# Forward pass of adaLN-modulated S5, GLU, pooling and feed-forward layers

A Trainium2 kernel in Tile, and a series of changes to it. Each change is traced through the code, then its result is given.

`s5` runs the state-space layer, and between its steps `feed` multiplies tiles of the modulation weights `A["ada"]` by `cpad` on TensorE; `units` lists 80 such tiles, 16 for each of modules 0 to 4. `main` runs the GLU, the pooling and two feed-forward blocks: `ensure` loads weight pieces through `st` buffers, splits each into a float16 high and low part in `ring`, and TensorE sums three products into PSUM. Between pieces `some` advances the generator `gemv`, which loads one `ada` tile into `st[3]` in one step and adds it, scaled by `cpad`, to `gac` on VectorE in the next. After 16 tiles `gac` is summed over the partitions and a module of `mod` is written; `some` pays a credit for each load, `busy` is true between a load and its update, and `need` drives `gemv` until a module is complete. The framework derives the semaphores between engines and DMAs from the order in which the code issues its accesses to each tile.

## The inputs

The reference program's inputs, by name, type and shape:

~~~text
x: float32 [1, 256, 2048]
c: float32 [1, 2048]
ctx: float32 [1, 256, 2048]
c_ctx: float32 [2048]
ada_w: float32 [2, 2048, 12288]
ada_b: float32 [2, 12288]
norm_g: float32 [2, 4, 2048]
s5_lam_re: float32 [1, 2, 128, 64]
s5_lam_im: float32 [1, 2, 128, 64]
s5_log_step: float32 [1, 2, 128]
s5_b_re: float32 [1, 2, 128, 64, 16]
s5_b_im: float32 [1, 2, 128, 64, 16]
s5_c_re: float32 [1, 2, 128, 16, 64]
s5_c_im: float32 [1, 2, 128, 16, 64]
s5_d: float32 [1, 2048]
s5_glu_w: float32 [1, 2048, 4096]
pool_w: float32 [1, 4, 512, 512]
pool_scale: float32 [1, 2048]
ffn_up: float32 [2, 2048, 11264]
ffn_conv: float32 [2, 3, 11264]
ffn_conv_b: float32 [2, 11264]
ffn_down: float32 [2, 5632, 2048]
~~~

## The kernel

This version passes the check below. Parts that the changes do not touch are left out, as marked.

~~~python
import concourse.bass as bass
from concourse import mybir
F16 = mybir.dt.float16
F32 = mybir.dt.float32
I32 = mybir.dt.int32
AF = mybir.ActivationFunctionType
OP = mybir.AluOpType
PSUM = bass.MemoryType.PSUM
DRAM = bass.MemoryType.DRAM
P = 128
NT = 16
SEQ = 256
NG = 128
HG = 64
NFF = 44
WS = 128.0
EPS = 1e-6
MAGIC = 12582912.0
C_ID, C_BO, C_ON, C_MK, C_SEL, C_E = 0, 128, 256, 384, 400, 408
C_N = C_E + 1024
Q_AB, Q_NG, Q_CB, Q_PS, Q_D, Q_C = 0, 192, 320, 496, 512, 528
Q_N = Q_C + 32
class Net:
    def __init__(self, tc, A):
        self.tc, self.nc, self.A = tc, tc.nc, A
    def tt(self, out, a, b, op):
        self.nc.vector.tensor_tensor(out=out, in0=a, in1=b, op=op)
    def mul(self, out, a, b):
        self.tt(out, a, b, OP.mult)
    def add(self, out, a, b):
        self.tt(out, a, b, OP.add)
    def sub(self, out, a, b):
        self.tt(out, a, b, OP.subtract)
    def ts(self, out, a, s1, op0, s2=None, op1=None):
        if op1 is None:
            self.nc.vector.tensor_scalar(out, a, s1, None, op0)
        else:
            self.nc.vector.tensor_scalar(out, a, s1, s2, op0, op1)
    def stt(self, out, a, s, b, op0, op1):
        self.nc.vector.scalar_tensor_tensor(out, a, s, b, op0, op1)
    def act(self, out, a, f, scale=1.0, bias=0.0):
        if isinstance(bias, float) and bias == 0.0:
            self.nc.scalar.activation(out, a, f, scale=scale)
        else:
            self.nc.scalar.activation(out, a, f, bias=bias, scale=scale)
    def copy(self, out, a, scale=1.0):
        self.act(out, a, AF.Copy, scale)
    def mm(self, out, l, r, start, stop):
        self.nc.tensor.matmul(out, l, r, start=start, stop=stop)
    def rsqrt(self, y, a, t):
        yi = y.bitcast(I32)
        ti = t.bitcast(I32)
        self.ts(ti, a.bitcast(I32), 1, OP.logical_shift_right)
        self.ts(yi, ti, -1.0, OP.mult, 1597463007.0, OP.add)
        for _ in range(3):
            self.stt(t, y, -0.5, y, OP.mult, OP.mult)
            self.mul(t, t, a)
            self.stt(y, t, 1.5, y, OP.add, OP.mult)
    def exp(self, out, x, t1, t2):
# ... lines 60 to 79 left out
        yield 1
        self.stt(out, out, 1.0, x, OP.mult, OP.add)
        yield 1
        self.ts(out, out, 1.0, OP.add)
# ... lines 84 to 88 left out
    def sincos(self, sn, cs, x, j, z, u, v):
# ... lines 90 to 93 left out
        for c in (1.5703125, 4.837512969970703125e-4, 7.54978995489188216e-8):
            self.stt(x, j, -c, x, OP.mult, OP.add)
            yield 1
        self.mul(z, x, x)
# ... lines 98 to 119 left out
        yield 1
        self.stt(v, z, -0.5, v, OP.mult, OP.add)
        yield 1
        self.ts(v, v, 1.0, OP.add)
# ... lines 124 to 129 left out
        yield 1
        self.stt(j, x, -2.0, j, OP.mult, OP.add)
        yield 1
        self.ts(z, x, 0.5, OP.mult, -0.25, OP.add)
# ... lines 134 to 137 left out
        yield 1
        self.stt(x, z, -2.0, x, OP.mult, OP.add)
        yield 1
        self.ts(x, x, -2.0, OP.mult, 1.0, OP.add)
# ... lines 142 to 154 left out
        self.sub(cs, cs, u)
        yield 1
        self.mul(sn, sn, x)
        yield 1
        self.mul(cs, cs, x)
        yield 1
    PART = (
        [(m, c0, 512) for c0 in (0, 512) for m in range(2)]
        + [(m, 1024, 1024) for m in range(2)]
        + [(m, 0, 2048) for m in range(2, 12)]
    )
    def units(self):
        for i, (m, c0, n) in enumerate(self.PART[:9]):
            kn = 2048 // n
            for k in range(0, NT, kn):
                yield i, k, kn
    def feed(self, n=1):
        for _ in range(n):
            if self.todo:
                self.feed1()
    def feed1(self):
        self.finish()
        i, k0, kn = self.todo.pop(0)
        m, c0, n = self.PART[i]
        nq = n // 4
        w = self.st[self.unit % 3]
        self.nc.sync.dma_start(w, self.A["ada"][self.unit])
        w = w.rearrange("p (k n) -> p k n", k=kn)
        self.unit += 1
        if k0 == 0:
            self.gv = self.ps_gv.tile([P, nq], F32, tag="gv", name=f"gv{i}")
        for k in range(kn):
            for q in range(4):
                self.mm(
                    self.gv[32 * q : 32 * q + 32, :],
                    self.cpad[:, k0 + k, :],
                    w[:, k, q * nq : (q + 1) * nq],
                    k0 + k == 0,
                    k0 + k == NT - 1,
                )
        if k0 + kn == NT:
            self.full = i
    def finish(self):
        if self.full is None:
            return
        i = self.full
        self.full = None
        m, c0, n = self.PART[i]
        nq = n // 4
        nb = nq // 128
        rows = self.small.tile([P, nq], F32, tag="rows", name=f"rows{i}")
        self.copy(rows, self.gv)
        pc = self.ps_gc(f"gc{i}", nb)
        for b in range(nb):
            self.mm(pc[:, b, :], rows[:, b * 128 : (b + 1) * 128], self.con[:, C_SEL : C_SEL + 8], True, True)
        j0, nj = c0 // 128, n // 128
        ab = self.par[:, Q_AB + m * 16 + j0 : Q_AB + m * 16 + j0 + nj].rearrange("p (q b) -> p q b", q=4)
        pv = self.small.tile([P, 2, 4, nb], F32, tag="pcs", name=f"pcs{i}")
        self.copy(pv, pc.rearrange("p b (r q) -> p r q b", r=2))
        self.nc.gpsimd.tensor_tensor(
            out=self.mod[:, m, :, j0 : j0 + nj].rearrange("p r (q b) -> p r q b", q=4),
            in0=pv,
            in1=ab[:, None].to_broadcast([P, 2, 4, nb]),
            op=OP.add,
        )
    def run(self, dbg=None):
        tc, nc, A = self.tc, self.nc, self.A
        self.unit = 0
        self.full = None
        self.todo = list(self.units())
        with tc.tile_pool(name="const", bufs=1) as cp, tc.manual_schedule():
            self.con = cp.tile([P, C_E], F32, name="con")
            self.par = cp.tile([P, Q_N], F32, name="par")
            self.cpad = cp.tile([P, NT, 32], F32, name="cpad")
            self.mod = cp.tile([P, 12, 2, NT], F32, name="mod")
            self.Z = cp.tile([P, 4096], F32, name="Z")
            self.st = [cp.tile([P, 2048], F32, name=f"st{i}") for i in range(4)]
            self.G = cp.tile([P, 12288], F32, name="G")
            self.X = cp.tile([P, 4096], F32, name="X")
            self.Y = cp.tile([P, 4160], F32, name="Y")
            self.WH = cp.tile([P, 4096], F32, name="WH")
            self.WL = cp.tile([P, 4096], F32, name="WL")
# ... lines 237 to 239 left out
            self.one = cp.tile([P, 1], F32, name="one")
            nc.vector.memset(self.one, 1.0)
            nc.sync.dma_start(self.con, A["con"][:, :C_E])
            nc.sync.dma_start(self.par, A["par"])
            cc = self.par[:, Q_C : Q_C + 32].rearrange("p (k r) -> p k r", r=2)
            sg = cp.tile([P, NT, 2], F32, name="sg")
            self.act(sg, cc, AF.Sigmoid)
            nc.vector.memset(self.cpad, 0.0)
            self.mul(self.cpad[:, :, 0:2], sg, cc)
            self.ident = self.con[:, C_ID : C_ID + 128]
            self.ones = self.con[:, C_ON : C_ON + 128]
# ... lines 251 to 257 left out
    def s5(self, dbg):
        tc, nc, A = self.tc, self.nc, self.A
        con, par = self.con, self.par
        with tc.tile_pool(name="s5c", bufs=1) as cp, tc.tile_pool(name="tb", bufs=2) as tb, tc.tile_pool(
            name="small", bufs=1
        ) as self.small, tc.tile_pool(name="ps_gv", bufs=1, space=PSUM) as self.ps_gv, tc.tile_pool(
            name="s5y", bufs=1, space=PSUM
        ) as pp, tc.tile_pool(name="s5tr", bufs=2, space=PSUM) as ptr, tc.tile_pool(name="dr", bufs=1, space=DRAM) as dr:
            self.ps_gc = lambda nm, nb: pp.tile([P, nb, 8], F32, tag="gc", name=nm)
# ... lines 267 to 269 left out
            Z = [self.Z[:, i * 2048 : (i + 1) * 2048] for i in range(2)]
            U = self.Y.rearrange("p (g k) -> p g k", k=64)
            Bb = self.WH[:, 0:3072].rearrange("p (v x) -> p v x", v=3)
            TA = self.WH[:, 3072:4032].rearrange("p (k v g) -> p k v g", k=5, v=3)
            scr = dr.tile([16, P, 240], F32, name="scr")
            QX = cp.tile([P, 3, 8, HG], F32, name="QX")
            QY = self.st[3][:, 0:1536].rearrange("p (v s g) -> p v s g", v=3, s=8)
            QO = cp.tile([P, 3, 8, HG], F32, name="QO")
            ab = cp.tile([P, 2, NG], F32, name="ab")
            fr = cp.tile([P, 3, NG], F32, name="fr")
            rst = cp.tile([P, 2, 32], F32, name="rst")
            ck = cp.tile([P, 4, HG], F32, name="ck")
            gsc = cp.tile([P, 4, 4], F32, name="gsc")
# ... lines 283 to 296 left out
            def pos_lo(x):
                v = x.rearrange("p g (r j) -> p (g r) j", j=8)
                self.add(v, v, pos[:, 0:256][:, :, None].to_broadcast([P, 256, 8]))
            def pos_hi(x, tab):
                v = x.rearrange("p g (r j) -> p g r j", j=8)
                self.add(v, v, tab.rearrange("p (g x) -> p g x", g=64)[:, :, None, :].to_broadcast([P, 64, 4, 8]))
            def stats(x, v):
                st = ptr.tile([P, 16, 32], F32, tag="tr", name=f"st{v}")
                for h in range(2):
                    sq = e[4 + h].rearrange("p (g k) -> p g k", k=32)
                    self.act(sq, x[:, h * 64 : (h + 1) * 64], AF.Square)
                    for k in range(4):
                        self.mm(st, con[:, C_BO : C_BO + 128], sq[:, k * 16 : (k + 1) * 16], h == 0 and k == 0, h == 1 and k == 3)
                return st
            def stats2(st, v):
                a = self.small.tile([P, 32], F32, name=f"ra{v}")
                t = self.small.tile([P, 32], F32, name=f"rt{v}")
                nc.vector.tensor_reduce(a, st.rearrange("p g k -> p k g"), mybir.AxisListType.X, OP.add)
                self.ts(a, a, EPS, OP.add)
                self.rsqrt(rst[:, v], a, t)
            def rbc(v):
                return rst[:, v][:, None, :].to_broadcast([P, 64, 32])
            def do(*gens):
                gens = list(gens)
                while gens:
                    for g in list(gens):
                        if next(g, 0) == 0:
                            gens.remove(g)
            def all_(*gens):
                for g in gens:
                    yield from g
                    yield 1
# ... lines 329 to 377 left out
            def powers(h, pw):
                t = tb.tile([P, 2, 4, HG], F32, tag="t", name=f"pt{h}")
# ... lines 380 to 396 left out
            def q_b(QB, pw):
                for lo, s in ((0, 7), (64, 0)):
                    nc.gpsimd.memset(QB[lo : lo + 64, 0, s], 0.0)
                    nc.gpsimd.memset(QB[lo : lo + 64, 1:3, s], 1.0)
                self.copy(QB[0:64, :, 0:7], pw[0:64, 1:4, 6::-1])
                self.copy(QB[64:128, :, 1:8], pw[64:128, 1:4, 0:7])
            def q_o(pw):
                self.copy(QO[0:64], pw[0:64, 1:4])
                self.copy(QO[64:128], pw[64:128, 1:4, ::-1])
            def q_a(pw):
                self.copy(TA[:, 0, 0:2], pw[:, 0:2, 7])
                t = self.small.tile([P, 2, HG], F32, name="qat", tag="sc1")
                for k in range(5):
                    if k < 4:
                        re, im = TA[:, k, 0], TA[:, k, 1]
                        self.mul(t[:, 0], re, re)
                        self.mul(t[:, 1], im, im)
                        self.stt(TA[:, k + 1, 1], re, 2.0, im, OP.mult, OP.mult)
                        self.sub(TA[:, k + 1, 0], t[:, 0], t[:, 1])
                    self.ts(TA[:, k, 2], TA[:, k, 1], -1.0, OP.mult)
            def gsc4(q, r, l):
                return q[:, r, :, l : l + 8].rearrange("p s g -> p g s")[:, :, :, None].to_broadcast([P, 8, 8, 16])
            def c_load(h, b):
                t = self.small.tile([P, 2, 8, 16], F32, name=f"cb{h}_{b}", tag="cb", bufs=3)
                nc.gpsimd.dma_start(t, A["c"][h * 8 + b])
                self.cb[h, b] = t
            self.cb = {}
            def b_ops(h, b, QB, Bk, Bt):
# ... lines 425 to 427 left out
                Cz = self.small.tile([P, 4, 2, 2, 32], F32, name=f"Cz{h}_{b}", tag="Cz", bufs=2)
# ... lines 429 to 439 left out
                for r in range(2):
                    ps = ptr.tile([P, 8, 128], F32, tag="tr", name=f"pb{h}_{b}_{r}")
# ... lines 442 to 444 left out
                lg = ptr.tile([P, 2, 512], F32, tag="tr", name=f"lg{h}_{b}")
# ... lines 446 to 457 left out
                L = self.small.tile([P, 15, 16], F32, name=f"L{h}_{b}", tag="L", bufs=2)
                self.copy(L[:, 7:15].rearrange("p s c -> p (s c)"), lg[:, 1, 0:128])
                self.copy(L[:, 0:7].rearrange("p s c -> p (s c)"), lg[:, 0, 0:112])
                dm = self.small.tile([P, 2, 16], F32, name=f"dm{h}_{b}", tag="dm", bufs=2)
# ... lines 462 to 467 left out
            def s_unit(h, b, Bt):
                bt = Bt.rearrange("p (g r x) -> p g r x", g=8, r=2)
                for g in range(0, 8, 4):
                    G = b * 8 + g
                    ps = ptr.tile([P, 4, 2, 128], F32, tag="tr", name=f"pS{h}_{b}_{g}")
# ... lines 473 to 482 left out
            def tree(ga, gb):
                n, st = 16, 2
                ng = gb - ga
                for lev in range(5):
# ... lines 487 to 489 left out
                    A_ = TA[:, lev, 0, ga:gb][:, None, None, :].to_broadcast([P, n, 2, ng])
                    B_ = TA[:, lev, 1:3, ga:gb][:, None].to_broadcast([P, n, 2, ng])
                    t = [tb.tile([P, n, 2, ng], F32, tag="t", name=f"tr{self.nst}_{i}") for i in range(2)]
# ... lines 493 to 500 left out
            def scan(fill, hook):
                A_ = TA[:, 0, 0][:, None, :].to_broadcast([P, 2, HG])
                for k in range(31):
                    H = Sl[:, k]
                    t1 = self.small.tile([P, 2, HG], F32, name=f"sc1_{self.nst}", tag="sc1")
                    t2 = self.small.tile([P, 2, HG], F32, name=f"sc2_{self.nst}", tag="sc2")
# ... lines 507 to 513 left out
            def o_view(b):
                k = b % 3
                return self.G[:, k * 3072 : (k + 1) * 3072].rearrange("p (v g s c) -> p v g s c", v=3, g=8, s=8)
# ... lines 517 to 519 left out
            def c_ops(h, b):
                cb = self.cb.pop((h, b))
                cd = self.small.tile([P, 8, 16], F32, name=f"cd{h}_{b}", tag="cd", bufs=2)
                O = o_view(b)
                l = b * 8
                def k(r):
                    c = cd if r == 0 else cb[:, r - 1]
                    self.mul(O[:, r], c[:, :, None, :].to_broadcast([P, 8, 8, 16]), gsc4(QO, r, l))
# ... lines 528 to 535 left out
            def m_load(h, b):
                d = scr[h * 8 + b : h * 8 + b + 2].rearrange("u (g c) x -> c (u g) x", c=16)
                for s in range(8):
                    nc.scalar.dma_start(Mt[16 * s : 16 * s + 16], d[:, :, (7 - s) * 16 : (7 - s) * 16 + 128])
            def m_turn(h, b):
                ps = ptr.tile([P, 8, 128], F32, tag="tr", name=f"pm{h}_{b}")
                for g in range(8):
                    nc.tensor.transpose(ps[:, g], Mt[:, 8 * (b % 2) + g], self.ident)
                self.copy(Mm[b % 3], ps)
            def hist(b):
                Hs = Hm[b % 2]
                l = b * 8
                self.copy(Hs[0:64, :, 1:3], Sl[0:64, :, :, l : l + 8].rearrange("p k r g -> p g r k"))
                self.copy(Hs[64:128, :, 1:3], Sl[64:128, ::-1, :, l : l + 8].rearrange("p k r g -> p g r k"))
                nc.gpsimd.tensor_tensor(out=Hs[:, :, 0], in0=Hs[:, :, 1], in1=Hs[:, :, 2], op=OP.add)
# ... lines 551 to 562 left out
            def y_out(J, y):
                q = tb.tile([P, 8, 8, 16], F32, tag="t", name=f"gq{J}")
                z = tb.tile([P, 8, 8, 16], F32, tag="t", name=f"gz{J}")
# ... lines 566 to 574 left out
                ps = ptr.tile([P, 8, 4, 32], F32, tag="tr", name=f"pz{J}")
# ... lines 576 to 582 left out
            def columns(J, es):
                c = slice(4 * J, 4 * J + 4)
                for v in range(2):
                    self.stt(gsc[:, 2 * v], self.mod[:, 1, v, c], 1.0, par[:, Q_NG + 4 * J : Q_NG + 4 * J + 4], OP.add, OP.mult)
                    self.ts(gsc[:, 2 * v + 1], self.mod[:, 0, v, c], 0.0, OP.add)
                pk = ptr.tile([P, 8, 4, 4], F32, tag="tr", name=f"pk{J}")
                for g in range(8):
                    self.mm(pk[:, g], es[:, g], gsc, True, True)
                j = 32 * (J % 2)
                self.copy(ck[:, :, j : j + 32].rearrange("p v (g q) -> p v g q", g=8), pk.rearrange("p g v q -> p v g q"))
            def modulate(b0, b1):
                n = (b1 - b0) * 8
                for v in (0, 1):
                    sl = U[:, b0 * 8 : b1 * 8, 32 * (1 - v) : 32 * (1 - v) + 32]
                    self.mul(sl, sl, ck[:, 2 * v, b0 * 8 : b0 * 8 + n][:, :, None].to_broadcast([P, n, 32]))
                for v in (0, 1):
                    sl = U[:, b0 * 8 : b1 * 8, 32 * (1 - v) : 32 * (1 - v) + 32]
                    self.add(sl, sl, ck[:, 2 * v + 1, b0 * 8 : b0 * 8 + n][:, :, None].to_broadcast([P, n, 32]))
            def scaled(b0, b1):
                s = slice(b0 * 8, b1 * 8)
                self.mul(U[:, s, 32:64], xr[:, s], rst[:, 1][:, None, :].to_broadcast([P, (b1 - b0) * 8, 32]))
                self.mul(U[:, s, 0:32], cx[:, s], rst[:, 0][:, None, :].to_broadcast([P, (b1 - b0) * 8, 32]))
# ... lines 605 to 647 left out
            def inputs():
                self.mul(U[:, 0:HG, 0:32], rc, rbc(0))
                yield 1
                pos_hi(rx, tab)
                yield 1
                self.mul(rx, rx, rbc(1))
            es2 = tb.tile([P, 8, 128], F32, tag="t", name="es2")
            nc.gpsimd.dma_start(es2, A["con"][:, C_E:].rearrange("p (g x) -> p g x", g=8))
            def hook0(k):
                if k % 3:
                    self.feed(1)
                if k in (27, 30):
                    columns(2 + (k == 30), es2)
                if k == 8:
                    m_turn(0, 0)
                    m_turn(0, 1)
                    m_load(0, 2)
                if k == 28:
                    m_turn(0, 2)
# ... lines 667 to 670 left out
            def readout(h, extra):
# ... lines 672 to 675 left out
                for b in range(8):
                    if b % 4 == 0:
                        y = pp.tile([P, 1024], F32, tag="y", name=f"y{h}_{b}")
                    y_unit(b, y)
                    if b % 4 == 3:
                        out = y_out(2 * h + b // 4, y)
                        next(out)
                    if b + 2 < 8:
                        hist(b + 2)
# ... lines 685 to 697 left out
                    if b in (3, 5, 6):
                        next(out, None)
                    extra(b)
                return out
            def modulate1(j, lat):
                s, g = slice(32 * j, 32 * j + 32), [P, 32, 32]
                c = lambda v: ck[:, v, s][:, :, None].to_broadcast(g)
                if lat:
                    self.mul(rx[:, s], rx[:, s], c(0))
                    self.add(U[:, s, 32:64], rx[:, s], c(1))
                else:
                    self.mul(U[:, s, 0:32], U[:, s, 0:32], c(2))
                    self.add(U[:, s, 0:32], U[:, s, 0:32], c(3))
            Bk = [e[3], e[2]] * 4
            bm = [e[4], e[0], Z[1], e[5], e[4], Z[1], e[5], e[4]]
            def extra0(b):
                if b == 1:
                    modulate1(0, False)
                if b == 2:
                    modulate1(1, False)
                if b == 5:
                    q_o(pw)
                    q_a(pw)
                    modulate1(0, True)
                if b == 7:
                    b_ops(1, 0, QY, Bk[0], bm[0])
            out = readout(0, extra0)
            b_ops(1, 1, QY, Bk[1], bm[1])
            next(out)
            s_unit(1, 0, bm[0])
            next(out)
            modulate1(1, True)
            do(out)
            for b in range(1, 8):
# ... lines 732 to 743 left out
            def hook1(k):
                if k % 2:
                    self.feed(1)
                if k == 8:
                    m_turn(1, 0)
                    m_turn(1, 1)
                    m_load(1, 2)
                if k == 28:
                    m_turn(1, 2)
# ... lines 753 to 755 left out
            do(readout(1, lambda b: None))
            print("units", self.unit)
            self.feed(-self.unit % 16)
            self.finish()
    def main(self):
        tc, nc, A = self.tc, self.nc, self.A
        par, con = self.par, self.con
        with tc.tile_pool(name="m1", bufs=1) as mp, tc.tile_pool(name="tm", bufs=2) as tm, tc.tile_pool(
            name="mps", bufs=6, space=PSUM
        ) as mps, tc.tile_pool(name="mst", bufs=1, space=PSUM) as mst:
            x = self.X.rearrange("p (k t) -> p k t", t=SEQ)
            ym = self.Y[:, 0:4096].rearrange("p (k t) -> p k t", t=SEQ)
            ghi, glo = (self.G[:, i * 5632 : (i + 1) * 5632].bitcast(F16).rearrange("p (k t) -> p k t", t=SEQ) for i in range(2))
            acc = self.G[:, 11264:12288].rearrange("p (v t) -> p v t", v=4)
            ring = [[t[:, i * 1024 : (i + 1) * 1024].bitcast(F16) for t in (self.WH, self.WL)] for i in range(4)]
            gac = mp.tile([P, 2048], F32, name="gac")
            vec = mp.tile([P, 3, NT], F32, name="vec")
            cvs = mp.tile([P, 2, 3, 88], F32, name="cvs")
            pcm = mp.tile([P, 8 * 4 + 8 * 64], F32, name="pcm")
            uh = lambda k: self.zh[k // 8][:, k % 8]
            ul = lambda k: self.zl[k // 8][:, k % 8]
            cvf = cvs.rearrange("p l w t -> p (l w t)")
            nc.gpsimd.dma_start(pcm, A["pcm"])
            nc.gpsimd.dma_start(cvf, A["cv"])
            nc.gpsimd.dma_start(x, A["xcm"])
            self.slot = 0
            def stage():
                self.slot += 1
                return self.st[self.slot % 3]
            def position():
                self.add(
                    x[:, 0:8].rearrange("p i (r c) -> p (i r) c", c=64),
                    x[:, 0:8].rearrange("p i (r c) -> p (i r) c", c=64),
                    pcm[:, 0:32][:, :, None].to_broadcast([P, 32, 64]),
                )
                self.add(
                    x[:, 8:16].rearrange("p i (r c) -> p i r c", c=64),
                    x[:, 8:16].rearrange("p i (r c) -> p i r c", c=64),
                    pcm[:, 32:].rearrange("p (i c) -> p i c", i=8)[:, :, None, :].to_broadcast([P, 8, 4, 64]),
                )
                self.ts(cvf, cvf, 1.0 / WS, OP.mult)
            def gate(l, n, m, s):
                q = Q_NG + (l * 4 + n) * 16
                self.stt(vec[:, 0], self.mod[:, l * 6 + m, 0], s, par[:, q : q + 16], OP.mult, OP.mult)
            def scale(l, n, m):
                q = Q_NG + (l * 4 + n) * 16
                self.stt(vec[:, 1], self.mod[:, l * 6 + m, 0], 1.0, par[:, q : q + 16], OP.add, OP.mult)
            def gemv():
                for i in range(self.unit // 16, 12):
                    for k in range(NT):
                        w = self.st[3]
                        nc.sync.dma_start(w, A["ada"][self.unit])
                        self.unit += 1
                        yield
                        c = self.cpad[:, k, 0:1]
                        if k == 0:
                            self.ts(gac, w, c, OP.mult)
                        else:
                            self.stt(gac, w, c, gac, OP.mult, OP.add)
                        yield
                    ps = mst.tile([P, NT], F32, tag="sm", name=f"gm{i}")
                    for j in range(NT):
                        self.mm(ps[:, j : j + 1], gac[:, j * 128 : j * 128 + 128], self.one, True, True)
                    self.add(self.mod[:, i, 0], ps, par[:, Q_AB + i * 16 : Q_AB + i * 16 + 16])
                    self.have = i
                self.rate = 0.0
                while True:
                    yield
            self.have = self.unit // 16 - 1
            self.credit = 0.0
            self.busy = False
            adv = gemv()
            def need(m):
                while self.have < m:
                    next(adv)
                    self.busy = not self.busy
            def some():
                self.credit += self.rate
                if self.busy or self.credit >= 1.0:
                    if not self.busy:
                        self.credit -= 1.0
                    next(adv)
                    self.busy = not self.busy
            pieces = []
            ready = {}
            self.piece = self.loaded = 0
            def ensure(p):
                while self.loaded <= p and self.loaded < len(pieces):
                    q = self.loaded
                    self.loaded += 1
                    src = pieces[q]
                    n = src.shape[-1]
                    w = stage()
                    nc.sync.dma_start(w[:, :n], src)
                    hi, lo = (t[:, :n] for t in ring[q % 4])
                    self.copy(hi, w[:, :n], WS)
                    self.stt(lo, w[:, :n], WS, hi, OP.mult, OP.subtract)
                    ready[q] = (hi, lo)
            def take():
                self.piece += 1
                return ready.pop(self.piece - 1)
            fins = []
            def step():
                for g in list(fins):
                    if next(g, 0) == 0:
                        fins.remove(g)
            def after():
                some()
                ensure(self.piece + 3)
                step()
            def drain():
                while fins:
                    step()
                ensure(self.piece + 3)
            def prods(ps, hi, lo, vh, vl, first, last):
                self.mm(ps, hi, vh, first, False)
                self.mm(ps, hi, vl, False, False)
                self.mm(ps, lo, vh, False, last)
            def pair(ps, fin):
                for k0 in (0, 8):
                    hi, lo = (t.rearrange("p (k v n) -> p k v n", k=8, v=2) for t in take())
                    for v in range(2):
                        for k in range(8):
                            prods(ps[v], hi[:, k, v], lo[:, k, v], uh(k0 + k), ul(k0 + k), k0 + k == 0, k0 + k == NT - 1)
                    if k0:
                        fins.append(fin)
                    after()
            def sums(i, ps, sq, s):
                self.nq += 1
                q = acc if i == 0 else tm.tile([P, 4, SEQ], F32, tag="q", name=f"q{self.nq}")
                self.act(ym[:, i], ps, AF.Copy, s)
                self.act(q[:, 0], ps, AF.Square, sq)
                if i == 0:
                    x0 = tm.tile([P, SEQ], F32, tag="y", name=f"x0{self.nq}")
                    self.act(x0, x[:, 0], AF.Square)
                if i < NT - 1:
                    self.act(q[:, 3], x[:, i + 1], AF.Square)
                self.act(q[:, 2], ym[:, i], AF.Square)
                yield 1
                self.stt(q[:, 1], ym[:, i], 2.0, x[:, i], OP.mult, OP.mult)
                if i == 0:
                    self.add(acc[:, 3], acc[:, 3], x0)
                elif i < NT - 1:
                    self.add(acc, acc, q)
                else:
                    self.last_q = q
            self.nq = 0
            def rsqrt2(y, a, t):
                self.ts(t.bitcast(I32), a.bitcast(I32), 1, OP.logical_shift_right)
                self.ts(y.bitcast(I32), t.bitcast(I32), -1.0, OP.mult, 1597463007.0, OP.add)
                c = lambda v, i: v[:, i : i + 1]
                for k in (3.0, 12.0, 768.0):
                    for i in range(2):
                        self.ts(c(t, i), c(y, i), c(a, i), OP.mult, c(y, i), OP.mult)
                    for i in range(2):
                        self.stt(c(y, i), c(t, i), -k, c(y, i), OP.add, OP.mult)
            def norms():
                self.nq += 1
                def total(t, n, nm):
                    ps = mst.tile([P, 4, 2], F32, tag="sm", name=f"{nm}{self.nq}")
                    for v in range(n - 1, -1, -1):
                        for hf in range(2):
                            self.mm(ps[:, v, hf : hf + 1], t[:, v, hf * 128 : hf * 128 + 128], self.ones[:, 0:1], True, True)
                    return ps[:, 0:n]
                sm = tm.tile([P, 4, 2], F32, tag="sa", name=f"sa{self.nq}")
                r = tm.tile([P, 2, 2], F32, tag="r", name=f"r{self.nq}")
                w = tm.tile([P, 2, 2], F32, tag="rw", name=f"rw{self.nq}")
                t = tm.tile([P, 2, 2], F32, tag="rt", name=f"rt{self.nq}")
                bc = mst.tile([P, 2, SEQ], F32, tag="bc", name=f"bc{self.nq}")
                dg = tm.tile([P, 2, 2, 128], F32, tag="dg", name=f"dg{self.nq}", bufs=1)
                for g in fins[:-1]:
                    for _ in g:
                        pass
                self.ts(sm, total(acc, 4, "pa"), 0.0, OP.add)
                self.ts(sm[:, 0], sm[:, 0], EPS, OP.add)
                self.ts(sm[:, 3], sm[:, 3], EPS, OP.add)
                drain()
                self.add(sm[:, 0:3], sm[:, 0:3], total(self.last_q, 3, "pq"))
                def spread(v):
                    for hf in range(2):
                        self.ts(dg[:, v, hf], self.ident, w[:, v, hf : hf + 1], OP.mult, -0.25, OP.mult)
                    for hf in range(2):
                        self.mm(bc[:, v, hf * 128 : hf * 128 + 128], self.ones, dg[:, v, hf], True, True)
                c = lambda v, i: v[:, i : i + 1]
                rsqrt2(w[:, 0], sm[:, 0], t[:, 0])
                self.ts(r[:, 0], w[:, 0], -1.0 / 8192.0, OP.mult)
                spread(0)
                for i in range(2):
                    self.ts(c(t[:, 0], i), c(sm[:, 2], i), c(r[:, 0], i), OP.mult, c(sm[:, 1], i), OP.add)
                for i in range(2):
                    self.ts(c(r[:, 1], i), c(t[:, 0], i), c(r[:, 0], i), OP.mult, c(sm[:, 3], i), OP.add)
                rsqrt2(w[:, 1], r[:, 1], t[:, 1])
                spread(1)
                return bc
            def chain(bc, sh):
                parts = [(0, 1), (1, 2)] + [(i, i + 2) for i in range(2, NT, 2)]
                tl = {}
                def op_t(a, b):
                    self.mul(ym[:, a:b], ym[:, a:b], bc[:, 0][:, None, :].to_broadcast([P, b - a, SEQ]))
                def op_x(a, b):
                    self.add(x[:, a:b], x[:, a:b], ym[:, a:b])
                def op_r(a, b):
                    t = tm.tile([P, 2, SEQ], F32, tag="u", name=f"u{self.nq}_{a}", bufs=3)
                    tl[a] = t
                    self.mul(t[:, : b - a], x[:, a:b], bc[:, 1][:, None, :].to_broadcast([P, b - a, SEQ]))
                    for i in range(a, b):
                        self.act(t[:, i - a], t[:, i - a], AF.Identity, vec[:, 1, i : i + 1], sh[:, i : i + 1])
                    self.copy(self.zh[a // 8][:, a % 8 : a % 8 + b - a], t[:, : b - a])
                def op_lo(a, b):
                    s = slice(a % 8, a % 8 + b - a)
                    self.sub(self.zl[a // 8][:, s], tl.pop(a)[:, : b - a], self.zh[a // 8][:, s])
# ... lines 967 to 977 left out
            def glu_fin(i, ps):
                sg = tm.tile([P, SEQ], F32, tag="sg", name=f"sg{i}")
                y = tm.tile([P, SEQ], F32, tag="y", name=f"y{i}")
                self.act(sg, ps[1], AF.Sigmoid, 1.0 / WS)
                self.stt(y, ps[0], 1.0 / WS, sg, OP.mult, OP.mult)
                yield 1
                yield from sums(i, y, 1.0, vec[:, 0, i : i + 1])
            def glu_job(i):
                ps = [mps.tile([P, SEQ], F32, tag="mm", name=f"pg{i}_{v}") for v in range(2)]
                pair(ps, glu_fin(i, ps))
            def up_fin(l, i, pv):
                h = tm.tile([P, 2, SEQ], F32, tag="hc", name=f"hc{l}_{i}")
                sg = tm.tile([P, SEQ], F32, tag="sg", name=f"sf{l}_{i}")
# ... lines 991 to 1005 left out
            def up_first(l, bc, sh):
# ... lines 1007 to 1009 left out
                pv = [mps.tile([P, SEQ], F32, tag="mm", name=f"pf{l}_{v}") for v in range(4)]
# ... lines 1011 to 1025 left out
            def up_job(l, i):
                ps = [mps.tile([P, SEQ], F32, tag="mm", name=f"pu{l}_{i}_{v}") for v in range(2)]
                pair(ps, up_fin(l, i, ps))
            def down_job(l, j):
                ps = mps.tile([P, SEQ], F32, tag="mm", name=f"pd{l}_{j}")
                for f0 in (0, 16, 32):
# ... lines 1032 to 1035 left out
                    if f0 == 32:
# ... lines 1037 to 1039 left out
                        fins.append(sums(j, ps, 1.0 / WS, vec[:, 0, j : j + 1]))
                        if j == NT - 1:
                            break
                    after()
            def ffn(l, bc, rates):
                self.rate = rates[0]
                up_first(l, bc, self.mod[:, l * 6 + 3, 0])
                for i in range(2, NFF):
                    up_job(l, i)
                self.rate = rates[1]
                for j in range(NT):
                    down_job(l, j)
            def pooling(bc):
# ... lines 1053 to 1056 left out
                nc.scalar.dma_start(band.rearrange("p h g t -> p (h g t)"), A["band"])
                self.mul(vec[:, 2], self.mod[:, 8, 0], par[:, Q_NG + 80 : Q_NG + 96])
                self.mul(vec[:, 2], vec[:, 2], par[:, Q_PS : Q_PS + 16])
                out = chain(bc, self.mod[:, 6, 0])
                done = 0
                def first(g):
                    nonlocal done
                    while done < 4 * g + 4:
                        done = next(out)
                    hi, lo = (t.rearrange("p (k n) -> p k n", k=4) for t in take())
                    vt = vts[g % 3]
                    pv = [mps.tile([P, 512], F32, tag="mm", name=f"pp{g}_{h}") for h in range(2)]
                    for k in range(4):
                        for h in range(2):
                            s = slice(h * 128, h * 128 + 128)
                            a, b = uh(4 * g + k)[:, s], ul(4 * g + k)[:, s]
                            self.mm(pv[h], a, hi[:, k], k == 0, False)
                            self.mm(pv[h], b, hi[:, k], False, False)
                            self.mm(pv[h], a, lo[:, k], False, k == 3)
                    for h in range(2):
                        self.copy(vt[:, h], pv[h], 1.0 / WS)
                def second(g):
                    vt = vts[g % 3]
                    for o in range(4):
                        ps = mps.tile([P, SEQ], F32, tag="mm", name=f"py{g}_{o}")
                        for h in range(2):
                            self.mm(ps, vt[:, h, o * 128 : o * 128 + 128], band[:, h, g], h == 0, h == 1)
                        i = g * 4 + o
                        fins.append(sums(i, ps, par[:, Q_PS + i : Q_PS + i + 1], vec[:, 2, i : i + 1]))
                        if i < NT - 1:
                            step()
                first(0)
                for g in range(1, 4):
# ... lines 1090 to 1094 left out
            def ffn_pieces(l):
                u = A["up"]
                a, b = half(u[l, 0]), half(u[l, 1])
                pieces.extend([a[0], b[0], a[1], b[1]])
                for i in range(2, NFF):
                    pieces.extend(half(u[l, i]))
                for j in range(NT):
                    d = A["down"][l, j]
                    pieces.extend([d[:, 0:2048], d[:, 2048:4096], d[:, 4096:5632]])
            for i in range(NT):
                pieces.extend(half(A["glu"][i]))
            ffn_pieces(0)
            pieces.extend(A["pool"][g] for g in range(4))
            ffn_pieces(1)
            ensure(3)
            need(2)
            position()
            gate(0, 1, 2, 1.0)
            self.rate = 0.8
            for i in range(NT):
                glu_job(i)
            need(4)
            scale(0, 2, 4)
            bc = norms()
            ffn(0, bc, (0.58, 0.8))
            need(7)
            scale(1, 0, 1)
            bc = norms()
            pooling(bc)
            need(10)
            scale(1, 2, 4)
            bc = norms()
            ffn(1, bc, (0.25, 0.25))
            bc = norms()
            for i in range(0, NT, 2):
                self.mul(ym[:, i : i + 2], ym[:, i : i + 2], bc[:, 0][:, None, :].to_broadcast([P, 2, SEQ]))
                self.add(x[:, i : i + 2], x[:, i : i + 2], ym[:, i : i + 2])
                nc.sync.dma_start(A["out"][:, i : i + 2], x[:, i : i + 2])
def prep(inputs):
    import numpy as np
    f = {k: np.asarray(v) for k, v in inputs.items()}
    D = {}
    col = lambda a: np.moveaxis(a.reshape(a.shape[:-1] + (-1, 128)), -1, 0)
    gam = np.arange(128).reshape(4, 4, 8).transpose(0, 2, 1).reshape(128)
    def ck(a):
        return a.reshape(32, 8, 128, 16)[:, :, gam].transpose(1, 3, 2, 0).reshape(128, 128, 32)
    x = f["x"][0]
    D["xck"] = ck(x)
# ... lines 1143 to 1146 left out
    def enc(n):
        a = np.arange(n, dtype=np.float32)[:, None] * om[None]
        return np.concatenate([np.sin(a), np.cos(a)], -1).astype(np.float32)
    er, ec = enc(4), enc(64)
    r_ck = np.broadcast_to(er.T.reshape(64, 16, 4)[gam[:64]].transpose(1, 0, 2)[None], (8, 16, 64, 4)).reshape(128, 256)
# ... lines 1152 to 1174 left out
    D["con"] = con
    par = [
        col(f["ada_b"].reshape(12, 2048)).reshape(128, 192),
        col(f["norm_g"].reshape(8, 2048)).reshape(128, 128),
# ... lines 1179 to 1182 left out
    ]
    D["par"] = np.concatenate(par, 1)
    D["cv"] = col(f["ffn_conv"].reshape(6, 11264)).reshape(128, 528)
    dp = lambda a: a[:, gam].transpose(0, 2, 1).reshape(128, 128)
# ... lines 1187 to 1196 left out
    D["cz"] = cz.reshape(16, 128, 4, 2, 2, 32)
    ada = []
    for m, c0, n in Net.PART:
        w = f["ada_w"][m // 6][:, (m % 6) * 2048 + c0 : (m % 6) * 2048 + c0 + n]
        kn = 2048 // n
        ada.append(w.reshape(16 // kn, kn, 128, n).transpose(0, 2, 1, 3).reshape(16 // kn, 128, 2048))
    D["ada"] = np.concatenate(ada)
    D["glu"] = f["s5_glu_w"][0].reshape(16, 128, 2, 16, 128).transpose(3, 1, 0, 2, 4).reshape(16, 128, 4096)
    D["up"] = f["ffn_up"].reshape(2, 16, 128, 2, 44, 128).transpose(0, 4, 2, 1, 3, 5).reshape(2, 44, 128, 4096)
    D["down"] = f["ffn_down"].reshape(2, 44, 128, 16, 128).transpose(0, 3, 2, 1, 4).reshape(2, 16, 128, 5632)
    D["pool"] = f["pool_w"][0].reshape(4, 4, 128, 512).transpose(0, 2, 1, 3).reshape(4, 128, 2048)
    return {k: np.ascontiguousarray(v, np.float32) for k, v in D.items()}
def kernel(**inputs):
    import numpy as np
    import concourse.bacc as bacc
    import concourse.tile as tile
    from concourse.bass_utils import run_bass_kernel_spmd
    nc = bacc.Bacc("TRN2", target_bir_lowering=False, num_devices=1)
    arrays = prep(inputs)
    A = {k: nc.dram_tensor(k, v.shape, mybir.dt.from_np(v.dtype), kind="ExternalInput").ap() for k, v in arrays.items()}
    A["out"] = nc.dram_tensor("out_0_dram", (128, 16, 256), F32, kind="ExternalOutput").ap()
# ... lines 1218 to 1223 left out
~~~

## The check

Each version is built for the chip and then run in the instruction-level simulator with its race detector on. The run must end, and the outputs must be finite and agree with the reference within bounds. A version can fail by a data race (a PSUM bank conflict among them), a semaphore race, a deadlock, NaN or inf, wrong values, a read of memory that it has not written, or a refusal by the build. The simulator fills memory that was never written with NaN and refuses most reads of bytes that still belong to an earlier tile. Tile gives a tile its slot at its first write; tiles of one tag take their slots in the order in which the code first writes them, while other ready work may be reordered; a deadlock over slots is found when the kernel is built.

## Change 1, to the kernel above

~~~diff
--- before.py
+++ after.py
@@ -161,7 +161,8 @@
     PART = (
         [(m, c0, 512) for c0 in (0, 512) for m in range(2)]
         + [(m, 1024, 1024) for m in range(2)]
-        + [(m, 0, 2048) for m in range(2, 12)]
+        + [(m, 0, 2048) for m in range(2, 5)]
+        + [(m, c0, 512) for m in range(5, 12) for c0 in range(0, 2048, 512)]
     )
     def units(self):
         for i, (m, c0, n) in enumerate(self.PART[:9]):
~~~

The change splits the `PART` entries for modules 5 to 11 into four 512-column blocks each, so `prep` packs those `ada` tiles as four row blocks of 512 columns. Two things are to be checked: whether the rows and columns `gemv` assigns to each `A["ada"]` tile through `cpad[:, k, 0:1]` and `gac` match the packing, and whether `PART[:9]` in `units` still covers the tiles that `feed1` consumes.

`prep` walks `Net.PART` with `kn = 2048 // n`. For 512 columns `kn` is 4, so a tile holds four 128-row blocks of the same 512 columns, side by side. Tile t of a module from 5 up now holds column block t // 4 and row blocks 4 * (t % 4) to 4 * (t % 4) + 3. `gemv` still takes tile k whole as row block k of columns 0 to 2047, with `c = self.cpad[:, k, 0:1]`. Tile 0 puts row block 1 of columns 0 to 511 into `gac[:, 512:1024]`, times the `cpad` of row block 0; tile 1 adds row block 4 to `gac[:, 0:512]`, times that of row block 1. Rows and columns both mismatch.

`PART[:9]` still holds four blocks of 512, two of 1024 and three of 2048, so `feed1` sees the same 80 tiles of modules 0 to 4. Modules 5 to 11 can come only from `gemv`. Each still has 16 tiles of the same shape, so every access is in range and ordered, and the sums are finite but wrong. `scale(1, 0, 1)`, `chain` and `pooling` then read them from `mod`.

Verdict: it gives wrong values.

Result: the version gave wrong values.

~~~text
output 0 (1, 256, 2048): relative error 5.335e-01 (under 2e-2 is asked for); farthest at (0, 104, 1348): -5.116537570953369 for 1.0535435676574707
~~~

## Change 2, to the kernel above

This one passes the check and is taken as given; later changes start from it.

~~~diff
--- before.py
+++ after.py
@@ -780,8 +780,11 @@
             nc.gpsimd.dma_start(x, A["xcm"])
             self.slot = 0
             def stage():
+                if self.busy and self.slot >= self.held + 3:
+                    next(adv)
+                    self.busy = False
                 self.slot += 1
-                return self.st[self.slot % 3]
+                return self.st[self.slot % 4]
             def position():
                 self.add(
                     x[:, 0:8].rearrange("p i (r c) -> p (i r) c", c=64),
@@ -803,7 +806,8 @@
             def gemv():
                 for i in range(self.unit // 16, 12):
                     for k in range(NT):
-                        w = self.st[3]
+                        w = stage()
+                        self.held = self.slot
                         nc.sync.dma_start(w, A["ada"][self.unit])
                         self.unit += 1
                         yield
@@ -860,9 +864,9 @@
                     if next(g, 0) == 0:
                         fins.remove(g)
             def after():
+                step()
                 some()
                 ensure(self.piece + 3)
-                step()
             def drain():
                 while fins:
                     step()
@@ -1110,13 +1114,13 @@
             need(2)
             position()
             gate(0, 1, 2, 1.0)
-            self.rate = 0.8
+            self.rate = 0.6
             for i in range(NT):
                 glu_job(i)
             need(4)
             scale(0, 2, 4)
             bc = norms()
-            ffn(0, bc, (0.58, 0.8))
+            ffn(0, bc, (0.42, 0.7))
             need(7)
             scale(1, 0, 1)
             bc = norms()
~~~

## Change 3, on top of change 2

~~~diff
--- before.py
+++ after.py
@@ -1114,7 +1114,7 @@
             need(2)
             position()
             gate(0, 1, 2, 1.0)
-            self.rate = 0.6
+            self.rate = 0.8
             for i in range(NT):
                 glu_job(i)
             need(4)
~~~

The change raises the rate during the `glu_job` loop from 0.6 to 0.8, with `gemv` and `ensure` sharing the four `st` buffers. Two things are to be checked: whether the `st` buffer at `held` is read into `gac` before `stage` returns it again at this pace, and whether `busy` is false whenever `gemv` calls `stage`, so that `adv` is not re-entered.

The 16 jobs call `after` 32 times. At 0.8 the first call holds 0.8 credits and loads nothing, the second loads, the third updates, and so on: 16 loads on the even calls cost 16 of 25.6 credits. At 0.6, 2j calls earn 1.2j credits, so the j-th load falls on the same call. The loop's order of loads and updates is unchanged; 9.6 credits instead of 3.2 go on into `ffn(0)`, where loads may come earlier. In the loop each `ensure` loads one piece, so `slot` is `held + 1` when the next `some` issues the update. Where a longer run of pieces brings `slot` to `held + 3`, the branch in `stage` issues the update before `self.st[self.slot % 4]` returns to the held buffer.

`gemv` calls `stage` only in a load step. `some` and `need` alternate load and update steps, flipping `busy` after `next(adv)` returns, so a load step runs with `busy` false. The branch in `stage` runs an update step and sets `busy` false, which is the same flip. `adv` is therefore suspended whenever the branch resumes it, and more credit only brings loads, updates and `mod` writes forward; each module of `mod` is written once, so an early write overwrites nothing.

Verdict: it passes the check.

Result: the version passed the check.

## Change 4, on top of change 2

~~~diff
--- before.py
+++ after.py
@@ -1120,7 +1120,7 @@
             need(4)
             scale(0, 2, 4)
             bc = norms()
-            ffn(0, bc, (0.42, 0.7))
+            ffn(0, bc, (0.58, 0.8))
             need(7)
             scale(1, 0, 1)
             bc = norms()
~~~

The change raises the rates of `ffn(0)` from 0.42 and 0.7 to 0.58 and 0.8, with `gemv` and `ensure` sharing the four `st` buffers. Two things are to be checked: whether `stage` forces the `gac` update of the buffer at `held` before that buffer is loaded again, and whether `busy` stays in step with the load and accumulate yields of `gemv` through `some`, `need` and `stage`.

Two calls of `some` earn 0.84 credits at 0.42 and 1.16 at 0.58, while a load on every second call costs 1. The new rates sustain that spacing through `ffn(0)`, so loads fall on other calls than in the version it starts from. The guard depends on no spacing: a load leaves `held` equal to `slot`, three more `stage` calls return the three other buffers, and the fourth finds `self.slot >= self.held + 3`. If `busy` is still true, `next(adv)` issues the `gac` update there, before `ensure` issues its DMA into that buffer. If `busy` is false, the update has already been issued. Either way the tracked dependency holds the DMA behind the read.

The yields of `gemv` alternate load and update until the idle ones after module 11, and until then `busy` true means that the next step is an update. `some` and `need` flip it once per `next(adv)`. `stage` resumes the generator only with `busy` true and sets it false, also one flip. `self.have = i` runs on the way into the next load step, or into the idle yields after module 11, so `need` stops with a consistent flag. Higher rates only issue loads, updates and the writes of `mod` earlier, and each module is written once, so an early write overwrites nothing.

Verdict: it passes the check.

Result: the version passed the check.
